# Encoder block: chunked attention, memory attention, pooling, gated merge, feed-forward

A Trainium2 kernel in raw Bass, and a series of changes to it. Each change is traced through the code, then its result is given.

The kernel runs five engine programs side by side, ordered only by counting semaphores. The sync engine streams weights in chunks through two raw buffers; the Scalar engine writes a rounded high part and the Vector engine the remainder, so that each product with a streamed weight is built from three matmuls by `three`. Rows are normalised with gains held on all partitions, transposed on the Tensor engine through PSUM banks 4 to 7, and projected step by step, while GpSimd computes the inverse roots and the pooling windows. Attention units, gates and merges are interleaved with those steps. The output projection, second norm and feed-forward part follow, with each row block of the output and down projections accumulating in its own PSUM pair.

## The inputs

The reference program's inputs, by name, type and shape:

~~~text
x: float32 [1, 512, 1024]
mem: float32 [1, 256, 1024]
norm_mix_pre: float32 [1, 1024]
norm_mix_post: float32 [1, 1024]
norm_mem: float32 [1, 1024]
w_in: float32 [1, 1024, 5376]
rel_bias: float32 [32, 16]
attn_sinks: float32 [1, 16]
w_mem_kv: float32 [1, 1024, 1024]
w_pool_map: float32 [1, 4, 128, 128]
pool_scale: float32 [1, 512]
w_branch_a: float32 [1, 1024, 1024]
w_branch_x: float32 [1, 512, 1024]
w_branch_p: float32 [1, 512, 1024]
w_out: float32 [1, 1024, 1024]
norm_ffn_pre: float32 [1, 1024]
norm_ffn_post: float32 [1, 1024]
w_ffn_gate: float32 [1, 1024, 2816]
w_ffn_up: float32 [1, 1024, 2816]
w_ffn_down: float32 [1, 2816, 1024]
~~~

## The kernel

This version passes the check below. Parts that the changes do not touch are left out, as marked.

~~~python
import math
from contextlib import ExitStack
import numpy as np
import concourse.bass as bass
from concourse import mybir
F32 = mybir.dt.float32
F32R = mybir.dt.float32r
BF16 = mybir.dt.bfloat16
ALU = mybir.AluOpType
ACT = mybir.ActivationFunctionType
AX_X = mybir.AxisListType.X
P = 128
SEQ, D, N_MEM = 512, 1024, 256
TT, MT, KT = SEQ // P, N_MEM // P, D // P
CHUNK = 64
NC_ = SEQ // CHUNK
A_HEADS, HD, GROUPS = 16, 64, 2
KEYS = 2 * CHUNK
X_HEADS = 4
POOL_WINDOWS = (2, 4, 8, 16)
PAD = 16
D_FF = 2816
FT = D_FF // P
EPS = 1e-6
A_SCALE = float(HD) ** -0.5
X_SCALE = float(P) ** -0.5
REL_BUCKETS = 32
K_COL = A_HEADS * HD
V_COL = K_COL + P
QX_COL = V_COL + P
PIN_COL = QX_COL + X_HEADS * P
GATE_COL = PIN_COL + 4 * P
A_UNITS = GROUPS * NC_
X_UNITS = X_HEADS * 2
UNITS = A_UNITS + X_UNITS
KB = 1024
PAIR_OF = (2, 0, 1, 3)
WARM_UP = (36, 4, 2, 24)
EARLY = 3
TAIL = 8
def bucket_ranges():
    rel = np.arange(-(KEYS - 1), CHUNK)[::-1]
    nb, n = REL_BUCKETS // 2, np.abs(rel)
    exact = nb // 2
    large = exact + (np.log(np.maximum(n, 1) / exact) / np.log(KEYS / exact) * (nb - exact)).astype(np.int32)
    ids = (rel > 0) * nb + np.where(n < exact, n, np.minimum(large, nb - 1))
    cuts = [0] + [i for i in range(1, len(ids)) if ids[i] != ids[i - 1]] + [len(ids)]
    return [(a, b, int(ids[a])) for a, b in zip(cuts, cuts[1:])]
def plan():
    steps = [[("mem", h)] for h in range(2 * X_HEADS)]
    steps += [[("k", 0)], [("v", 0)]]
    steps += [[("q", j)] for j in range(8)]
    steps += [[("qx", h)] for h in range(X_HEADS)]
    steps += [[("pin", g)] for g in range(4)]
    def gates(jp):
        return [[("gate", 6 * jp + 2 * b + i)] for b in range(3) for i in range(2)]
    def merge(jp):
        a = [[("a", 2 * jp)], [("a", 2 * jp + 1)]]
        return a + [[("p", j), ("x", j)] for j in (2 * jp, 2 * jp + 1)]
# ... lines 60 to 72 left out
def encoder_block(nc, x, mem, g_mix_pre, g_mix_post, g_mem, w_in, rel_bias, sinks, w_mem_kv, w_pool_map,
# ... lines 74 to 76 left out
    NS = len(steps)
# ... lines 78 to 84 left out
    for t in tiles:
        d = copied_no if t[0] in copied_kinds else merged_no
        d[t] = len(d) + 1
    def ap(t, offset, pattern):
        return bass.AP(t.tensor, t.offset + offset, pattern)
    def row_bcast(v, n=D):
        return ap(v, 0, [[0, P], [1, n]])
    BASE = 16512
    def sb(name, kb, shape, dt=F32):
        return nc.alloc_sbuf_tensor_at(name, shape, dt, offset=BASE + int(kb * KB))
# ... lines 95 to 127 left out
    out_at = [40, 48, 56, 64, 72, 80, 88, 196]
    wo_hi = [sb(f"wo_hi{k}", a, [P, D], F32R) for k, a in enumerate(out_at)]
    wo_lo = [sb(f"wo_lo{k}", a + 4, [P, D], F32R) for k, a in enumerate(out_at)]
    x1 = sb("x1", 128, [P, TT, D])
    g_post_b = sb("g_post_b", 144, [P, D])
# ... lines 133 to 136 left out
    silu = [sb(f"silu{i}", 180 + 2 * i, [P, SEQ]) for i in range(2)]
    prod = [sb(f"prod{i}", 184 + 2 * i, [P, SEQ]) for i in range(2)]
    down_at = [188, 16, 24, 32, 196, 148, 156, 164, 172]
    ND = len(down_at)
    wd_hi = [sb(f"wd_hi{k}", a, [P, D], F32R) for k, a in enumerate(down_at)]
    wd_lo = [sb(f"wd_lo{k}", a + 4, [P, D], F32R) for k, a in enumerate(down_at)]
    w_map = sb("w_map", 204, [P, 4, P])
    square1 = sb("square1", 204, [P, D], BF16)
    ident = sb("ident", 206, [P, P])
    small_at = [206.5]
    def small(name, shape):
        t = sb(name, small_at[0], shape)
        small_at[0] += 32 * math.ceil(4 * int(np.prod(shape[1:])) / 32) / KB
        return t
    sink = small("sink", [P, GROUPS, 4])
    scale_p = small("scale_p", [P, 4])
    inv_count = small("inv_count", [P, PAD])
    minus_half, warm = small("minus_half", [P, 1]), small("warm", [P, 1])
    part_meansq = small("part_meansq", [P, 26])
# ... lines 156 to 164 left out
    rel_dram = nc.dram_tensor("rel_scratch", [A_HEADS, 192], F32, kind="Internal").ap()
    NORM_MEM, NORM_X, NORM_MIX, NORM_POST = 0, MT, MT + TT, MT + 3 * TT
    norm_parts = [1] * NORM_MIX + [2, 1] * TT + [2] * TT
    norm_part = [sum(norm_parts[:n]) for n in range(len(norm_parts))]
    with ExitStack() as ctx:
        pair = [ctx.enter_context(nc.psum_tensor(f"pair{i}", [P, 2, SEQ], F32)) for i in range(4)]
        def bk(i):
            return pair[i // 2][:, i % 2, :]
        def row_banks(t):
            return pair[PAIR_OF[t]][:, :, :].rearrange("p a b -> p (a b)")
        def row_bank(t, h):
            return bk(2 * PAIR_OF[t] + h)
        scores = pair[2]
        def sem(name):
            return ctx.enter_context(nc.semaphore(name))
        raw_in = [sem(f"raw_in{i}") for i in range(2)]
        mem_loaded = [sem(f"mem_loaded{i}") for i in range(MT)]
        x_loaded = [sem(f"x_loaded{i}") for i in range(TT)]
        x_again = [sem(f"x_again{i}") for i in range(TT)]
        gain_loaded = {n: sem(f"gain_{n}") for n in ("mem", "pre", "post", "ffn_pre", "ffn_post")}
        rel_loaded, rel_built, rel_saved, bias_loaded = (sem(n) for n in ("rel_loaded", "rel_built", "rel_saved", "bias_loaded"))
        smalls_loaded = sem("smalls_loaded")
        consts_ready, pads_ready, warmed = sem("consts_ready"), sem("pads_ready"), sem("warmed")
        pool_chain, vec_chain = sem("pool_chain"), sem("vec_chain")
        weights_hi, weights_split = sem("weights_hi"), sem("weights_split")
        squares_summed, rstd_ready = sem("squares_summed"), sem("rstd_ready")
        rows_normed, rows_turned, turned_hi, turned_split = (sem(n) for n in ("rows_normed", "rows_turned", "turned_hi", "turned_split"))
        tile_full, tile_copied, tile_merged = sem("tile_full"), sem("tile_copied"), sem("tile_merged")
        scores_full, scores_read, neg_max_ready, exps_done = (sem(n) for n in ("scores_full", "scores_read", "neg_max_ready", "exps_done"))
        probs_ready, probs_turned, probsT_ready = (sem(n) for n in ("probs_ready", "probs_turned", "probsT_ready"))
        o_full, o_hi_done, o_split = sem("o_full"), sem("o_hi_done"), sem("o_split")
        pool_diff_ready, map_hi_done = sem("pool_diff_ready"), sem("map_hi_done")
        sigmoid_ready, mixed_ready, mrg_hi_done, mrg_split = (sem(n) for n in ("sigmoid_ready", "mixed_ready", "mrg_hi_done", "mrg_split"))
        out_full, rows_gained, x1_ready = sem("out_full"), sem("rows_gained"), sem("x1_ready")
        ffn_full, silu_ready, prod_ready, f_hi_done, f_split = (sem(n) for n in ("ffn_full", "silu_ready", "prod_ready", "f_hi_done", "f_split"))
        down_used, down_full, result_ready, stored = (sem(n) for n in ("down_used", "down_full", "result_ready", "stored"))
        w_in_v = w_in.rearrange("(k p) n -> p k n", p=P)
        w_mem_v = w_mem_kv.rearrange("(k p) n -> p k n", p=P)
# ... lines 203 to 225 left out
        def raw_view(s):
            r = raw[s // 2 % 2]
            if stream[s][0] in ("out", "down"):
                return r[:, s % 2, :]
            return r[:, :, :].rearrange("p a (k c) -> p (a k) c", c=2 * P)[:, :, P * (s % 2):P * (s % 2) + P]
        def split_at(s):
            kind, n = stream[s]
            if kind == "step":
                return w_hi[n % 3][:, :, :], w_lo[n % 3][:, :, :]
            if kind == "ffn":
                return w_hi[n % 4][:, :, :], w_lo[n % 4][:, :, :]
            if kind == "out":
                return wo_hi[n][:, :], wo_lo[n][:, :]
            return wd_hi[n % ND][:, :], wd_lo[n % ND][:, :]
        def wait_split_free(eng, s):
# ... lines 241 to 260 left out
            elif kind == "down":
                eng.wait_ge(down_used, n - ND + 1)
        def split_hi(eng, s):
            if s % 2 == 0:
                eng.wait_ge(raw_in[s // 2 % 2], 32 * (s // 4 + 1))
            wait_split_free(eng, s)
            eng.activation(split_at(s)[0], raw_view(s), ACT.Copy).then_inc(weights_hi, 1)
        def split_lo(eng, s):
            eng.wait_ge(weights_hi, s + 1)
            hi, lo = split_at(s)
            eng.tensor_tensor(lo, raw_view(s), hi.bitcast(F32), ALU.subtract).then_inc(weights_split, 1)
        def stream_upto(step):
            return at_stream[("step", min(step + 2, NS - 1))] + 1
        def unit_of(u):
            if u < A_UNITS:
                return "a", u // NC_, u % NC_
            return "x", (u - A_UNITS) // 2, (u - A_UNITS) % 2
        def o_at(u, hi):
            kind, a, b = unit_of(u)
            if kind == "a":
                return (oa_hi if hi else oa_lo)[:, 4 * a:4 * a + 4, CHUNK * b:CHUNK * b + CHUNK]
            return (ox_hi if hi else ox_lo)[:, a, 2 * P * b:2 * P * b + 2 * P]
        def o_psum(u):
            v = bk(7)[:, 0:2 * P]
            return v.rearrange("p (j q) -> p j q", j=4) if u < A_UNITS else v
        def turned_at(e, hi):
            t, h = (e // 2, e % 2) if e < 2 * MT else (e // 2 - MT, e % 2)
            dst = ((memT_hi, memT_lo) if e < 2 * MT else (hT_hi, hT_lo))[0 if hi else 1]
            return dst[:, 4 * h:4 * h + 4, P * t:P * t + P]
        def as4(v):
            return v.rearrange("p (j q) -> p j q", j=4)
        E_MEM, E_X = 2 * MT, 2 * MT + 2 * TT
        E_MV, E_V = E_X + 2, E_X + 4
        block = ctx.enter_context(nc.Block())
        @block.sync
        def _(sp):
            chunks = len(stream) // 2
            def load_chunk(c):
                if c >= 2:
                    sp.wait_ge(weights_split, 2 * c - 2)
                for h, src in enumerate(chunk_halves(stream[2 * c])):
                    dst = raw[c % 2][:, h, :]
                    if len(src.shape) == 3:
                        dst = dst.rearrange("p (k n) -> p k n", k=4)
                    sp.dma_start(dst, src).then_inc(raw_in[c % 2], 16)
            for m in range(MT):
                sp.dma_start(mem_in[:, m, :], mem[P * m:P * m + P, :]).then_inc(mem_loaded[m], 16)
            sp.dma_start(g_mem_b[:, :], row_bcast(g_mem)).then_inc(gain_loaded["mem"], 16)
            load_chunk(0)
            load_chunk(1)
            sp.dma_start(g_mix_pre_b[:, :], row_bcast(g_mix_pre)).then_inc(gain_loaded["pre"], 16)
            for t in range(TT):
                sp.dma_start(x_in[:, t, :], x[P * t:P * t + P, :]).then_inc(x_loaded[t], 16)
            for half in range(2):
                sp.dma_start(sink[64 * half:64 * half + 64, :, :], ap(sinks, 8 * half, [[0, 64], [4, 2], [1, 4]]))\
                  .then_inc(smalls_loaded, 16)
            sp.dma_start(scale_p[:, :], pool_scale).then_inc(smalls_loaded, 16)
            for c in range(2, 6):
                load_chunk(c)
            sp.dma_start(w_map[:, :, :], w_pool_map.rearrange("g c d -> c g d")).then_inc(smalls_loaded, 16)
            sp.wait_ge(rel_built, 1)
            sp.dma_start(rel_dram, rel_row[:, :]).then_inc(rel_saved, 16)
            for i in range(4 * GROUPS):
                if i % 3 == 0:
                    load_chunk(6 + i // 3)
                if i == 0:
                    sp.wait_ge(rel_saved, 16)
                g, pr = divmod(i, 4)
                for half in range(2):
                    head = 8 * g + 4 * (pr % 2) + pr // 2 + 2 * half
                    sp.dma_start(bias_back[64 * half:64 * half + 64, g, pr, :],
                                 ap(rel_dram, 192 * head, [[1, CHUNK], [1, KEYS]])).then_inc(bias_loaded, 16)
            last_out = at_stream[("out", KT - 1)] // 2
            for c in range(9, chunks):
                load_chunk(c)
                if c == last_out:
                    sp.wait_ge(tile_full, len(tiles))
                    for t in range(TT):
                        sp.dma_start(x1[:, t, :], x[P * t:P * t + P, :]).then_inc(x_again[t], 16)
                    sp.dma_start(g_post_b[:, :], row_bcast(g_mix_post)).then_inc(gain_loaded["post"], 16)
                    sp.dma_start(g_ffn_pre_b[:, :], row_bcast(g_ffn_pre)).then_inc(gain_loaded["ffn_pre"], 16)
                if c == at_stream[("ffn", 20)] // 2:
                    sp.wait_ge(x1_ready, TT)
                    sp.dma_start(g_post_b[:, :], row_bcast(g_ffn_post)).then_inc(gain_loaded["ffn_post"], 16)
            for t in range(TT):
                for h in range(2):
                    sp.wait_ge(result_ready, 2 * t + h + 1)
                    sp.dma_start(out[P * t:P * t + P, 512 * h:512 * h + 512], x1[:, t, 512 * h:512 * h + 512])\
                      .then_inc(stored, 16)
            sp.wait_ge(stored, 32 * TT)
        @block.gpsimd
        def _(pool):
            pool.memset(ident[:, :], 0.0).then_inc(pool_chain, 1)
            pool.memset(minus_half[:, :], -0.5).then_inc(consts_ready, 1)
            for i in range(PAD):
                pool.memset(inv_count[:, i:i + 1], 1.0 / (i + 1)).then_inc(consts_ready, 1)
            pool.wait_ge(pool_chain, 1)
            pool.affine_select(out=ident[:, :], in_=ident[:, :], compare_op=ALU.not_equal, fill=1.0, base=0,
                               pattern=[[-1, P]], channel_multiplier=1).then_inc(consts_ready, 1)
            pool.memset(k_dup[:, :, 0:CHUNK], 0.0).then_inc(pads_ready, 1)
            pool.memset(vT[:, 0:CHUNK], 0.0).then_inc(pads_ready, 1)
            pool.wait_ge(consts_ready, PAD + 2)
            chain = [1]
            def link(ins):
                chain[0] += 1
                ins.then_inc(pool_chain, 1)
                pool.wait_ge(pool_chain, chain[0])
            def inverse_rms(n):
                c = norm_part[n]
                pool.wait_ge(squares_summed, c + 1)
                link(pool.tensor_scalar(meansq[:, n:n + 1], part_meansq[:, c:c + 1], 1.0, EPS, ALU.mult, ALU.add))
                if norm_parts[n] == 2:
                    pool.wait_ge(squares_summed, c + 2)
                    link(pool.tensor_tensor(meansq[:, n:n + 1], meansq[:, n:n + 1], part_meansq[:, c + 1:c + 2], ALU.add))
                pool.tensor_tensor(rstd[:, n:n + 1], meansq[:, n:n + 1], minus_half[:, :], ALU.pow)\
                    .then_inc(rstd_ready, 1)
            for n in range(MT + TT):
                inverse_rms(n)
            pool.wait_ge(rows_turned, E_V)
            for i in range(4):
                pool.memset(pooled[i][:, 0:PAD], 0.0).then_inc(pads_ready, 1)
            pool.wait_ge(pads_ready, 6)
            for g, w in enumerate(POOL_WINDOWS):
                src = pooled[g % 2]
                pool.wait_ge(tile_copied, copied_no[("pin", g)])
                if g >= 1:
                    pool.wait_ge(tile_full, tile_no[("map", g - 1)] + 1)
                cur, d, n = src, 1, 0
                while d < w:
                    nxt = pooled[2 + n % 2]
                    link(pool.tensor_tensor(nxt[:, PAD:], cur[:, PAD:], cur[:, PAD - d:PAD + SEQ - d], ALU.add))
                    cur, d, n = nxt, 2 * d, n + 1
                diff = pooled[2 + n % 2]
                link(pool.tensor_scalar(diff[:, PAD:], cur[:, PAD:], 1.0 / w, 0.0, ALU.mult, ALU.add))
                link(pool.tensor_tensor(diff[:, PAD:PAD + w - 1], cur[:, PAD:PAD + w - 1], inv_count[:, 0:w - 1], ALU.mult))
                pool.tensor_tensor(diff[:, PAD:], diff[:, PAD:], src[:, PAD:], ALU.subtract).then_inc(pool_diff_ready, 1)
            for n in range(NORM_MIX, NORM_MIX + 3 * TT):
                inverse_rms(n)
        def diff_at(g):
            return pooled[2 + (g + 1) % 2]
        @block.scalar
        def _(act):
            act.dma_start(relT[:, :], rel_bias).then_inc(rel_loaded, 16)
            act.wait_ge(consts_ready, 1)
            act.activation(warm[:, :], minus_half[:, :], ACT.Square).then_inc(warmed, 1)
            def mean_square(src, n, scratch, h=0):
                c = norm_part[n] + h
                act.activation(scratch, src, ACT.Square, scale=1.0 / math.sqrt(D),
                               accum_out=part_meansq[:, c:c + 1]).then_inc(squares_summed, 1)
                act.wait_ge(squares_summed, c + 1)
            def turn_hi(e):
                act.wait_ge(rows_turned, e + 1)
                act.activation(turned_at(e, True), as4(bk(4 + e % 4)), ACT.Copy).then_inc(turned_hi, 1)
            def probsT_copy(u):
                act.wait_ge(probs_turned, u + 1)
                if u >= 1:
                    act.wait_ge(o_full, u)
                act.activation(probsT[:, :, :], as4(bk(6)), ACT.Copy).then_inc(probsT_ready, 1)
            def exps(u):
                kind, a, b = unit_of(u)
# ... lines 421 to 435 left out
            def o_hi(u):
                act.wait_ge(o_full, u + 1)
                act.activation(o_at(u, True), o_psum(u), ACT.Copy).then_inc(o_hi_done, 1)
            def take(t):
                kind, i = t
# ... lines 441 to 443 left out
                if kind == "mem":
                    dst = mk[:, i, :] if i < X_HEADS else mvT[:, i - X_HEADS, :]
                    act.activation(dst, src[:, 0:N_MEM], ACT.Copy).then_inc(tile_copied, 1)
                elif kind == "k":
                    act.wait_ge(pads_ready, 2)
# ... lines 449 to 465 left out
                elif kind == "gate":
                    if i >= 12:
                        act.wait_ge(mrg_split, 2 * (i // 6) - 2)
                    act.activation(gates[:, i % 12, :], src, ACT.Copy).then_inc(tile_copied, 1)
                elif kind == "map":
                    act.activation(op_hi[:, i, :], src, ACT.Copy, scale=scale_p[:, i:i + 1]).then_inc(map_hi_done, 1)
            def sigmoids(j):
                for b in range(3):
                    i = 6 * (j // 2) + 2 * b + j % 2
                    act.wait_ge(tile_copied, copied_no[("gate", i)])
                    v = gates[:, i % 12, :]
                    act.activation(v, v, ACT.Sigmoid).then_inc(sigmoid_ready, 1)
            def merged_hi(j):
                act.wait_ge(mixed_ready, j + 1)
                act.activation(mrg_hi[:, j, :], mixed[j % 2][:, :], ACT.Copy).then_inc(mrg_hi_done, 1)
            for m in range(MT):
                act.wait_ge(mem_loaded[m], 16)
                mean_square(mem_in[:, m, :], NORM_MEM + m, square0[:, :])
            for m in range(MT):
                for h in range(2):
                    turn_hi(2 * m + h)
                split_hi(act, m)
            done = 2
            for s in range(NS):
                u = s - UNIT0
                if s < TT:
                    act.wait_ge(x_loaded[s], 16)
                    mean_square(x_in[:, s, :], NORM_X + s, square0[:, :])
                if 0 <= u - 2 < UNITS:
                    o_hi(u - 2)
                if s >= 2 and steps[s - 2][0][0] == "p":
                    merged_hi(steps[s - 2][0][1])
                while done < stream_upto(s):
                    split_hi(act, done)
                    done += 1
                if 0 <= u - 1 < UNITS:
# ... lines 502 to 515 left out
            def h2_hi(t):
                for h in range(2):
                    act.wait_ge(rows_turned, E_V + 2 * t + h + 1)
                    act.activation(h2T_hi[:, 4 * h:4 * h + 4, P * t:P * t + P], as4(row_bank(t, h)), ACT.Copy)\
                        .then_inc(turned_hi, 1)
# ... lines 521 to 538 left out
            for e in range(2 * FT):
# ... lines 540 to 543 left out
                if i < 2:
                    if f >= 1:
                        act.wait_ge(prod_ready, 2 * f - 1 + i)
                    act.activation(silu[i][:, :], bk(i), ACT.Silu).then_inc(silu_ready, 1)
                else:
                    n = 2 * f + i - 2
                    act.wait_ge(prod_ready, n + 1)
                    act.activation(f_hi[:, n, :], prod[i - 2][:, :], ACT.Copy).then_inc(f_hi_done, 1)
            while done < len(stream):
                split_hi(act, done)
                done += 1
            for t in range(TT):
                for h in range(2):
                    act.wait_ge(down_full, 2 * t + h + 1)
                    mean_square(row_bank(t, h), NORM_POST + t, square1[:, 0:512], h)
        @block.vector
        def _(dve):
            chain = [0]
            def link(ins):
                chain[0] += 1
                ins.then_inc(vec_chain, 1)
                dve.wait_ge(vec_chain, chain[0])
            def norm_rows(dst, src, n, gain):
                dve.wait_ge(rstd_ready, n + 1)
                dve.scalar_tensor_tensor(out=dst, in0=src, scalar=rstd[:, n:n + 1], in1=gain, op0=ALU.mult,
                                         op1=ALU.mult).then_inc(rows_normed, 1)
            def turn_lo(e):
                dve.wait_ge(turned_hi, e + 1)
                dve.tensor_tensor(turned_at(e, False), as4(bk(4 + e % 4)), turned_at(e, True).bitcast(F32),
                                  ALU.subtract).then_inc(turned_split, 1)
            def maxima(u):
                kind, a, b = unit_of(u)
                pr, mx = probs[u % 2], row_max[u % 2]
                dve.wait_ge(scores_full, u + 1)
                if kind == "a":
                    if u == 0:
                        dve.wait_ge(bias_loaded, 16 * 16)
                        v = bias_back[:, :, :, :]
                        back = bass.AP(v.tensor, v.offset + KEYS - 1, [list(v.ap[0]), [KEYS, 4 * GROUPS], [-1, KEYS]])
                        link(dve.tensor_copy(bias[:, :, :, :].rearrange("p g a k -> p (g a) k"), back))
                        dve.wait_ge(smalls_loaded, 16 * 4)
# ... lines 585 to 615 left out
            def o_lo(u):
                dve.wait_ge(o_hi_done, u + 1)
                dve.tensor_tensor(o_at(u, False), o_psum(u), o_at(u, True).bitcast(F32), ALU.subtract)\
                   .then_inc(o_split, 1)
            def map_lo(g):
                dve.wait_ge(map_hi_done, g + 1)
                dve.scalar_tensor_tensor(out=op_lo[:, g, :], in0=bk(tile_no[("map", g)] % 4), scalar=scale_p[:, g:g + 1],
                                         in1=op_hi[:, g, :].bitcast(F32), op0=ALU.mult, op1=ALU.subtract)\
                   .then_inc(tile_merged, 1)
            def merge(t):
# ... lines 626 to 630 left out
                dve.wait_ge(sigmoid_ready, 3 * j + 3)
                if kind == "p" and j >= 1:
                    dve.wait_ge(mixed_ready, j)
                dst = mixed[j % 2] if kind == "a" else part
                dve.tensor_tensor(dst[:, :], bk(n % 4), gate, ALU.mult).then_inc(tile_merged, 1)
                dve.wait_ge(tile_merged, merged_no[t])
                if kind != "a":
                    ins = dve.tensor_tensor(mixed[j % 2][:, :], mixed[j % 2][:, :], part[:, :], ALU.add)
                    if kind == "p":
                        link(ins)
                    else:
                        ins.then_inc(mixed_ready, 1)
            def merged_lo(j):
                dve.wait_ge(mrg_hi_done, j + 1)
                dve.tensor_tensor(mrg_lo[:, j, :], mixed[j % 2][:, :], mrg_hi[:, j, :].bitcast(F32), ALU.subtract)\
                   .then_inc(mrg_split, 1)
                dve.wait_ge(mrg_split, j + 1)
            dve.wait_ge(gain_loaded["mem"], 16)
            for m in range(MT):
                norm_rows(mem_in[:, m, :], mem_in[:, m, :], NORM_MEM + m, g_mem_b[:, :])
            for m in range(MT):
                for h in range(2):
                    turn_lo(2 * m + h)
                split_lo(dve, m)
            dve.wait_ge(gain_loaded["pre"], 16)
            done = 2
            for s in range(NS):
                u = s - UNIT0
                if 0 <= u - 2 < UNITS:
                    o_lo(u - 2)
                if s >= 2 and steps[s - 2][0][0] == "p":
                    merged_lo(steps[s - 2][0][1])
                if 0 <= u < UNITS:
                    maxima(u)
                while done < stream_upto(s):
                    split_lo(dve, done)
                    done += 1
                if s < TT:
                    norm_rows(x_in[:, s, :], x_in[:, s, :], NORM_X + s, g_mix_pre_b[:, :])
                if s >= 1:
                    for t in steps[s - 1]:
# ... lines 672 to 686 left out
                if s == 11:
                    for e in range(E_X, E_V):
# ... lines 689 to 691 left out
                        else:
                            dst = v_c[:, 4 * (e - E_MV):4 * (e - E_MV) + 4, :]
                        dve.tensor_copy(dst, as4(bk(4 + e % 4))).then_inc(turned_split, 1)
                if 0 <= u < UNITS:
                    normalise(u)
# ... lines 697 to 700 left out
            def gained(t, h, n, number):
                dve.wait_ge(squares_summed, norm_part[n] + h + 1)
                dve.tensor_tensor(y[t % 2][:, 512 * h:512 * h + 512], row_bank(t, h),
                                  g_post_b[:, 512 * h:512 * h + 512], ALU.mult).then_inc(rows_gained, 1)
                dve.wait_ge(rows_gained, number)
            def add_rows(t, n, lo, hi):
                return dve.scalar_tensor_tensor(out=x1[:, t, lo:hi], in0=y[t % 2][:, lo:hi], scalar=rstd[:, n:n + 1],
                                                in1=x1[:, t, lo:hi], op0=ALU.mult, op1=ALU.add)
            def h2_lo(t):
                for h in range(2):
                    dve.wait_ge(turned_hi, E_X + 2 * t + h + 1)
                    dst = (slice(None), slice(4 * h, 4 * h + 4), slice(P * t, P * t + P))
                    dve.tensor_tensor(h2T_lo[dst], as4(row_bank(t, h)), h2T_hi[dst].bitcast(F32), ALU.subtract)\
                       .then_inc(turned_split, 1)
            while done < at_stream[("ffn", 0)]:
                split_lo(dve, done)
                done += 1
            dve.wait_ge(gain_loaded["post"], 16)
            dve.wait_ge(gain_loaded["ffn_pre"], 16)
            for t in range(TT):
                if t >= 1:
# ... lines 722 to 736 left out
            for e in range(2 * FT):
                f, i = divmod(e, 4)
                dve.wait_ge(ffn_full, e + 1)
                if i >= 2:
                    n = 2 * f + i - 2
                    dve.wait_ge(silu_ready, n + 1)
                    dve.tensor_tensor(prod[i - 2][:, :], silu[i - 2][:, :], bk(i), ALU.mult).then_inc(prod_ready, 1)
                split_lo(dve, done)
                done += 1
# ... lines 746 to 750 left out
            while done < len(stream):
                split_lo(dve, done)
                done += 1
            dve.wait_ge(gain_loaded["ffn_post"], 16)
            for t in range(TT):
                if t >= 2:
# ... lines 757 to 763 left out
        def _(pe):
            def three(dst, whi, wlo, xhi, xlo, first, last, swap=False):
                pairs = [(whi, xhi), (whi, xlo), (wlo, xhi)]
                if swap:
                    pairs = [(xhi, whi), (xhi, wlo), (xlo, whi)]
                for n, (a, b) in enumerate(pairs):
                    ins = pe.matmul(dst, a, b, start=first and n == 0, stop=last and n == 2)
                return ins
            def turn_to(dst, src):
                for i in range(4):
                    ins = pe.transpose(dst[:, P * i:P * i + P], src[:, P * i:P * i + P], ident[:, :])
                ins.then_inc(rows_turned, 1)
            def turn_rows(src, e):
                pe.wait_ge(rows_normed, e // 2 + 1)
                if E_MEM <= e:
                    pe.wait_ge(turned_split, e - 3)
                turn_to(bk(4 + e % 4), src)
            def tile(t, s, midway=None):
# ... lines 782 to 790 left out
                if kind == "map":
                    pe.wait_ge(pool_diff_ready, i + 1)
                    pe.matmul(dst, w_map[:, i, :], diff_at(i)[:, PAD:], start=True, stop=True).then_inc(tile_full, 1)
                    return
                whi, wlo = w_hi[s % 3], w_lo[s % 3]
# ... lines 796 to 802 left out
                if kind == "mem" and i == 0:
                    pe.wait_ge(turned_split, E_MEM)
                if kind == "k":
                    pe.wait_ge(turned_split, E_X)
# ... lines 807 to 839 left out
            def unit_turn(u):
                pe.wait_ge(probs_ready, u + 1)
                if u >= 1:
                    pe.wait_ge(probsT_ready, u)
                for i in range(4):
                    dst = i if u < A_UNITS else 2 * (i % 2) + i // 2
                    ins = pe.transpose(bk(6)[:, P * dst:P * dst + P], probs[u % 2][:, i, :], ident[:, :])
                ins.then_inc(probs_turned, 1)
            def unit_out(u):
# ... lines 849 to 852 left out
                if kind == "a":
                    for half in range(2):
                        ins = pe.matmul(bk(7)[64 * half:64 * half + 64, 0:2 * P], v_c[:, b, 64 * a:64 * a + 64],
                                        probsT[:, 2 * half:2 * half + 2, :], start=True, stop=True)
                else:
                    for m in range(MT):
                        ins = pe.matmul(bk(7)[:, 0:2 * P], mv[:, m, a, :], probsT[:, 2 * m:2 * m + 2, :],
                                        start=(m == 0), stop=(m == MT - 1))
                ins.then_inc(o_full, 1)
            def warm_up(n, bank):
                for _ in range(n):
                    pe.transpose(bk(bank)[:, 0:P], ident[:, :], ident[:, :])
            pe.wait_ge(consts_ready, PAD + 2)
            warm_up(WARM_UP[0], 7)
            for m in range(MT):
                warm_up(WARM_UP[1 + m], 7)
                for h in range(2):
                    turn_rows(mem_in[:, m, 512 * h:512 * h + 512], 2 * m + h)
            warm_up(WARM_UP[1 + MT], 3)
            for s in range(NS):
                u = s - UNIT0
                if 0 <= u < UNITS:
                    unit_scores(u)
                midway = (lambda: unit_turn(u - 1)) if 0 <= u - 1 < UNITS else None
                for t in steps[s]:
                    tile(t, s, midway)
                    midway = None
                if 0 <= u - 1 < UNITS:
                    unit_out(u - 1)
                if s < TT:
                    for h in range(2):
                        turn_rows(x_in[:, s, 512 * h:512 * h + 512], E_MEM + 2 * s + h)
                if s == 10:
                    pe.wait_ge(tile_copied, copied_no[("v", 0)])
                    for m in range(MT):
                        e = E_X + m
                        pe.wait_ge(turned_split, e - 3)
# ... lines 890 to 892 left out
                    for half in range(2):
                        e = E_MV + half
                        pe.wait_ge(turned_split, e - 3)
                        for i in range(4):
                            c = 4 * half + i
                            ins = pe.transpose(bk(4 + e % 4)[:, P * i:P * i + P], vT[:, CHUNK * c:CHUNK * c + P], ident[:, :])
                        ins.then_inc(rows_turned, 1)
            def turn_h2(t):
                pe.wait_ge(rows_normed, MT + TT + t + 1)
                for h in range(2):
                    turn_to(row_bank(t, h), y[t % 2][:, 512 * h:512 * h + 512])
            for t in range(TT):
                if t == 1:
                    pe.wait_ge(tile_merged, merged_no[tiles[-1]])
                for k in range(KT):
                    if t == 0:
                        pe.wait_ge(weights_split, at_stream[("out", k)] + 1)
                        pe.wait_ge(mrg_split, k + 1)
                    for h in range(2):
                        ins = three(row_bank(t, h), wo_hi[k][:, 512 * h:512 * h + 512], wo_lo[k][:, 512 * h:512 * h + 512],
                                    mrg_hi[:, k, P * t:P * t + P], mrg_lo[:, k, P * t:P * t + P],
                                    k == 0, k == KT - 1, swap=True)
                    if t >= 1 and k == 6:
                        turn_h2(t - 1)
                ins.then_inc(out_full, 1)
            def ffn_part(e, lo, hi):
                for k in range(KT):
                    ins = three(bk(e % 4)[:, lo:hi], w_hi[e % 4][:, k, :], w_lo[e % 4][:, k, :],
                                h2T_hi[:, k, lo:hi], h2T_lo[:, k, lo:hi], k == 0, k == KT - 1)
                return ins
            for e in range(EARLY):
                if e == EARLY - 1:
                    turn_h2(TT - 1)
                pe.wait_ge(weights_split, at_stream[("ffn", e)] + 1)
                pe.wait_ge(turned_split, E_V + 6)
                ffn_part(e, 0, 3 * P)
            pe.wait_ge(turned_split, E_V + 8)
            for e in range(EARLY):
                ffn_part(e, 3 * P, SEQ).then_inc(ffn_full, 1)
            for e in range(EARLY, 2 * FT):
                f, i = divmod(e, 4)
                pe.wait_ge(weights_split, at_stream[("ffn", e)] + 1)
                if f >= 1:
                    pe.wait_ge(silu_ready if i < 2 else prod_ready, 2 * f - 1 + i % 2)
                ffn_part(e, 0, SEQ).then_inc(ffn_full, 1)
            def down(t, k, halves=(0, 1)):
                s = k % ND
                for h in halves:
                    ins = three(row_bank(t, h), wd_hi[s][:, 512 * h:512 * h + 512], wd_lo[s][:, 512 * h:512 * h + 512],
                                f_hi[:, k, P * t:P * t + P], f_lo[:, k, P * t:P * t + P],
                                k == 0, k == FT - 1, swap=True)
                return ins
            pe.wait_ge(turned_split, E_V + 8)
# ... lines 946 to 962 left out
_INS = ["x", "mem", "norm_mix_pre", "norm_mix_post", "norm_mem", "w_in", "rel_bias", "attn_sinks", "w_mem_kv",
        "w_pool_map", "pool_scale", "w_branch_a", "w_branch_x", "w_branch_p", "w_out", "norm_ffn_pre",
        "norm_ffn_post", "w_ffn_gate", "w_ffn_up", "w_ffn_down"]
def kernel(**inputs):
    import concourse.bacc as bacc
    from concourse.bass_utils import run_bass_kernel_spmd
    nc = bacc.Bacc("TRN2", target_bir_lowering=False, num_devices=1)
    arrays, args = {}, []
    for name in _INS:
        a = np.ascontiguousarray(inputs[name])
        if name != "rel_bias":
            a = a[0]
        if name == "rel_bias":
            a = a.T
        elif name == "pool_scale":
            a = a.reshape(4, P).T
        elif name == "attn_sinks":
            a = a.reshape(GROUPS, 2, 2, 2).transpose(2, 0, 3, 1)
        a = np.ascontiguousarray(a)
        arrays[f"in_{name}"] = a
        args.append(nc.dram_tensor(f"in_{name}", a.shape, mybir.dt.from_np(a.dtype), kind="ExternalInput").ap())
    result = nc.dram_tensor("result", (SEQ, D), F32, kind="ExternalOutput").ap()
    encoder_block(nc, *args, result)
    r = run_bass_kernel_spmd(nc, [arrays], core_ids=[0])
    return r.results[0]["result"].reshape(1, SEQ, D)
~~~

## The check

Each version is built for the chip and then run in the instruction-level simulator with its race detector on. The run must end, and the outputs must be finite and agree with the reference within bounds. A version can fail by a data race (a PSUM bank conflict among them), a semaphore race, a deadlock, NaN or inf, wrong values, a read of memory that it has not written, or a refusal by the build. The simulator fills memory that was never written with NaN and refuses most reads of bytes that still belong to an earlier tile.

## Change 1, to the kernel above

~~~diff
--- before.py
+++ after.py
@@ -912,7 +912,7 @@
                         ins = three(row_bank(t, h), wo_hi[k][:, 512 * h:512 * h + 512], wo_lo[k][:, 512 * h:512 * h + 512],
                                     mrg_hi[:, k, P * t:P * t + P], mrg_lo[:, k, P * t:P * t + P],
                                     k == 0, k == KT - 1, swap=True)
-                    if t >= 1 and k == 6:
+                    if t >= 1 and k == 5:
                         turn_h2(t - 1)
                 ins.then_inc(out_full, 1)
             def ffn_part(e, lo, hi):
@@ -921,11 +921,10 @@
                                 h2T_hi[:, k, lo:hi], h2T_lo[:, k, lo:hi], k == 0, k == KT - 1)
                 return ins
             for e in range(EARLY):
-                if e == EARLY - 1:
-                    turn_h2(TT - 1)
                 pe.wait_ge(weights_split, at_stream[("ffn", e)] + 1)
                 pe.wait_ge(turned_split, E_V + 6)
                 ffn_part(e, 0, 3 * P)
+            turn_h2(TT - 1)
             pe.wait_ge(turned_split, E_V + 8)
             for e in range(EARLY):
                 ffn_part(e, 3 * P, SEQ).then_inc(ffn_full, 1)
@@ -974,8 +973,8 @@
             a = a[0]
         if name == "rel_bias":
             a = a.T
-        elif name == "pool_scale":
-            a = a.reshape(4, P).T
+        elif name in ("pool_scale", "norm_mem", "norm_mix_pre", "norm_ffn_pre"):
+            a = a.reshape(-1, P).T
         elif name == "attn_sinks":
             a = a.reshape(GROUPS, 2, 2, 2).transpose(2, 0, 3, 1)
         a = np.ascontiguousarray(a)
~~~

The change issues `turn_h2(t - 1)` after k = 5, moves `turn_h2(TT - 1)` behind the `EARLY` loop, and makes the host store three norm gains as `[P, 8]` transposes. Two things are to be checked: whether everything the `EARLY` loop waits for is reached before `turn_h2(TT - 1)` is issued, and whether `row_bcast` still reads those gains in column order.

`pe.wait_ge(turned_split, E_V + 6)` asks for six halves beyond `E_V`. `h2_lo` adds two per row block, and blocks 0, 1 and 2 are turned by `turn_h2(t - 1)` at t = 1, 2 and 3. Block 3 supplies counts 7 and 8, needed only by `pe.wait_ge(turned_split, E_V + 8)` behind the moved call. The `weights_split` waits count weight splits, and `split_lo` reads no turned rows; where the Vector engine issues the first three `ffn` splits is in lines left out. `turn_h2(TT - 1)` writes banks 6 and 7 while `ffn_part` for e = 0 to 2 writes banks 0 to 2, so the move alters no computed number.

On the host, `a.reshape(-1, P).T` is [128, 8], and the contiguous copy stores gain 128k + p at flat position 8p + k. `row_bcast` still reads `[[0, P], [1, n]]`, positions 0 to 1023 in order. Column i therefore receives gain 128(i % 8) + i // 8; only columns 0 and 1023 keep their own.

`w_in_v` and `w_mem_v` keep the feature order `(k p)`, so nothing undoes the permutation. `norm_rows` scales the memory and x rows with the wrong gains, and all projections inherit wrong values.

Verdict: it gives wrong values.

Result: the version gave wrong values.

~~~text
output 0 (1, 512, 1024): relative error 9.769e-02 (under 2e-2 is asked for); farthest at (0, 441, 157): -65.2002944946289 for -16.290067672729492
~~~

## Change 2, to the kernel above

~~~diff
--- before.py
+++ after.py
@@ -35,7 +35,7 @@
 UNITS = A_UNITS + X_UNITS
 KB = 1024
 PAIR_OF = (2, 0, 1, 3)
-WARM_UP = (36, 4, 2, 24)
+WARM_UP = (8, 4, 4, 12)
 EARLY = 3
 TAIL = 8
 def bucket_ranges():
@@ -143,6 +143,8 @@
     w_map = sb("w_map", 204, [P, 4, P])
     square1 = sb("square1", 204, [P, D], BF16)
     ident = sb("ident", 206, [P, P])
+    gain_row = [sb(f"gain_row{i}", 188 + 4 * i, [1, D]) for i in range(2)]
+    ones_row = sb("ones_row", 196, [1, P])
     small_at = [206.5]
     def small(name, shape):
         t = sb(name, small_at[0], shape)
@@ -186,6 +188,7 @@
         smalls_loaded = sem("smalls_loaded")
         consts_ready, pads_ready, warmed = sem("consts_ready"), sem("pads_ready"), sem("warmed")
         pool_chain, vec_chain = sem("pool_chain"), sem("vec_chain")
+        ones_ready, gain_spread, gain_copied = sem("ones_ready"), sem("gain_spread"), sem("gain_copied")
         weights_hi, weights_split = sem("weights_hi"), sem("weights_split")
         squares_summed, rstd_ready = sem("squares_summed"), sem("rstd_ready")
         rows_normed, rows_turned, turned_hi, turned_split = (sem(n) for n in ("rows_normed", "rows_turned", "turned_hi", "turned_split"))
@@ -305,10 +308,8 @@
                     sp.dma_start(dst, src).then_inc(raw_in[c % 2], 16)
             for m in range(MT):
                 sp.dma_start(mem_in[:, m, :], mem[P * m:P * m + P, :]).then_inc(mem_loaded[m], 16)
-            sp.dma_start(g_mem_b[:, :], row_bcast(g_mem)).then_inc(gain_loaded["mem"], 16)
             load_chunk(0)
             load_chunk(1)
-            sp.dma_start(g_mix_pre_b[:, :], row_bcast(g_mix_pre)).then_inc(gain_loaded["pre"], 16)
             for t in range(TT):
                 sp.dma_start(x_in[:, t, :], x[P * t:P * t + P, :]).then_inc(x_loaded[t], 16)
             for half in range(2):
@@ -351,6 +352,7 @@
         @block.gpsimd
         def _(pool):
             pool.memset(ident[:, :], 0.0).then_inc(pool_chain, 1)
+            pool.memset(ones_row[:, :], 1.0).then_inc(ones_ready, 1)
             pool.memset(minus_half[:, :], -0.5).then_inc(consts_ready, 1)
             for i in range(PAD):
                 pool.memset(inv_count[:, i:i + 1], 1.0 / (i + 1)).then_inc(consts_ready, 1)
@@ -400,6 +402,8 @@
             return pooled[2 + (g + 1) % 2]
         @block.scalar
         def _(act):
+            for i, (name, g) in enumerate((("mem", g_mem), ("pre", g_mix_pre))):
+                act.dma_start(gain_row[i][:, :], ap(g, 0, [[D, 1], [1, D]])).then_inc(gain_loaded[name], 16)
             act.dma_start(relT[:, :], rel_bias).then_inc(rel_loaded, 16)
             act.wait_ge(consts_ready, 1)
             act.activation(warm[:, :], minus_half[:, :], ACT.Square).then_inc(warmed, 1)
@@ -481,10 +485,10 @@
             for m in range(MT):
                 act.wait_ge(mem_loaded[m], 16)
                 mean_square(mem_in[:, m, :], NORM_MEM + m, square0[:, :])
-            for m in range(MT):
-                for h in range(2):
-                    turn_hi(2 * m + h)
-                split_hi(act, m)
+            split_hi(act, 0)
+            for e in range(E_MEM):
+                turn_hi(e)
+            split_hi(act, 1)
             done = 2
             for s in range(NS):
                 u = s - UNIT0
@@ -563,6 +567,10 @@
                 chain[0] += 1
                 ins.then_inc(vec_chain, 1)
                 dve.wait_ge(vec_chain, chain[0])
+            def copy_gain(i, dst):
+                dve.wait_ge(gain_spread, i + 1)
+                dve.tensor_copy(dst, pair[i][:, :, :].rearrange("p a b -> p (a b)")).then_inc(gain_copied, 1)
+                dve.wait_ge(gain_copied, i + 1)
             def norm_rows(dst, src, n, gain):
                 dve.wait_ge(rstd_ready, n + 1)
                 dve.scalar_tensor_tensor(out=dst, in0=src, scalar=rstd[:, n:n + 1], in1=gain, op0=ALU.mult,
@@ -645,14 +653,14 @@
                 dve.tensor_tensor(mrg_lo[:, j, :], mixed[j % 2][:, :], mrg_hi[:, j, :].bitcast(F32), ALU.subtract)\
                    .then_inc(mrg_split, 1)
                 dve.wait_ge(mrg_split, j + 1)
-            dve.wait_ge(gain_loaded["mem"], 16)
+            copy_gain(0, g_mem_b[:, :])
+            copy_gain(1, g_mix_pre_b[:, :])
             for m in range(MT):
                 norm_rows(mem_in[:, m, :], mem_in[:, m, :], NORM_MEM + m, g_mem_b[:, :])
-            for m in range(MT):
-                for h in range(2):
-                    turn_lo(2 * m + h)
-                split_lo(dve, m)
-            dve.wait_ge(gain_loaded["pre"], 16)
+            split_lo(dve, 0)
+            for e in range(E_MEM):
+                turn_lo(e)
+            split_lo(dve, 1)
             done = 2
             for s in range(NS):
                 u = s - UNIT0
@@ -859,16 +867,23 @@
                         ins = pe.matmul(bk(7)[:, 0:2 * P], mv[:, m, a, :], probsT[:, 2 * m:2 * m + 2, :],
                                         start=(m == 0), stop=(m == MT - 1))
                 ins.then_inc(o_full, 1)
-            def warm_up(n, bank):
+            def warm_up(n):
                 for _ in range(n):
-                    pe.transpose(bk(bank)[:, 0:P], ident[:, :], ident[:, :])
+                    pe.transpose(bk(3)[:, 0:P], ident[:, :], ident[:, :])
             pe.wait_ge(consts_ready, PAD + 2)
-            warm_up(WARM_UP[0], 7)
+            pe.wait_ge(ones_ready, 1)
+            warm_up(WARM_UP[0])
+            for i, name in enumerate(("mem", "pre")):
+                pe.wait_ge(gain_loaded[name], 16)
+                for h in range(2):
+                    ins = pe.matmul(bk(2 * i + h), ones_row[:, :], gain_row[i][:, 512 * h:512 * h + 512],
+                                    start=True, stop=True)
+                ins.then_inc(gain_spread, 1)
             for m in range(MT):
-                warm_up(WARM_UP[1 + m], 7)
+                warm_up(WARM_UP[1 + m])
                 for h in range(2):
                     turn_rows(mem_in[:, m, 512 * h:512 * h + 512], 2 * m + h)
-            warm_up(WARM_UP[1 + MT], 3)
+            warm_up(WARM_UP[1 + MT])
             for s in range(NS):
                 u = s - UNIT0
                 if 0 <= u < UNITS:
@@ -912,7 +927,7 @@
                         ins = three(row_bank(t, h), wo_hi[k][:, 512 * h:512 * h + 512], wo_lo[k][:, 512 * h:512 * h + 512],
                                     mrg_hi[:, k, P * t:P * t + P], mrg_lo[:, k, P * t:P * t + P],
                                     k == 0, k == KT - 1, swap=True)
-                    if t >= 1 and k == 6:
+                    if t >= 1 and k == 5:
                         turn_h2(t - 1)
                 ins.then_inc(out_full, 1)
             def ffn_part(e, lo, hi):
~~~

The change loads two gains as single rows, spreads them over partitions by matmul into `pair[0]` and `pair[1]`, copies them out on the Vector engine, and sends every warm-up transpose to `bk(3)`. Two things are to be checked: whether `gain_row` and `ones_row` occupy bytes no other live tensor uses, and whether `copy_gain` has read `pair[1]` before any later `warm_up` writes `bk(3)`.

`gain_row` takes 188 to 196 KB and `ones_row` the first 512 bytes at 196. Of the printed tensors, `prod[1]` ends at 188; `wd_hi[0]`, `wd_lo[0]`, `wd_hi[4]` and `wo_hi[7]` share these bytes. The `out` and `down` splits that fill them are issued after `turn_hi(0)`, whose `rows_turned` increment comes from a transpose queued behind the gain matmuls. The rows have been read by then.

`pair[1]` is banks 2 and 3, and `copy_gain(1, ...)` reads both once `gain_spread` is 2. The last gain matmul gives that count. The next Tensor engine work is `warm_up(WARM_UP[1])` at m = 0: four transposes into `bk(3)[:, 0:P]`, with no wait in front. The first wait after them is in `turn_rows`, on `rows_normed` 1, which the Vector engine gives only after both copies.

The four transposes and the copy thus run unordered on bank 3, all quadrants. The Trainium skill's page "PSUM — Partial Sum Buffer" says such accesses are not arbitrated and the reader can get wrong data. This is a data race.

Verdict: it fails with a data race.

Result: the version failed with a data race.

~~~text
PsumBankConflict: PSUM bank conflict (core 0): DVE READ(pair1) and the earlier PE WRITE(pair1) both use PSUM bank 3, partitions 0-31, and nothing orders them: the earlier instruction is PE instruction #16 and engine DVE is only synchronized with PE instructions through #12. Two engines may not access one 2048-byte PSUM bank within the same 32-partition quadrant at the same time, reads included and whether or not their bytes overlap (here partitions 0-127 on PE and 0-127 on DVE): the bank is one single-ported RAM per partition and the hardware does not arbitrate. On trn2 the NEFF runs to completion and NRT reports TRAINIUM_NC_ERROR_TYPE_PSUM_COLLISION (NRT_EXEC_COMPLETED_WITH_ERR, code 1004), a colliding read can return corrupted data and a colliding Activation or DVE write is mostly dropped; measured for every pairing of a PE write, an Activation read or write and a DVE read or write in one block, clean across quadrants and across banks. Order the two with a semaphore wait, or put them on different banks. (neuron-cc's scheduler fences such pairs, in a pass concourse does not run; Tile serializes the accesses to each PSUM bank.)
[cut]
~~~

## Change 3, to the kernel above

This one passes the check and is taken as given; some later changes start from it.

~~~diff
--- before.py
+++ after.py
@@ -35,7 +35,7 @@
 UNITS = A_UNITS + X_UNITS
 KB = 1024
 PAIR_OF = (2, 0, 1, 3)
-WARM_UP = (36, 4, 2, 24)
+WARM_UP = (8, 4, 4, 12)
 EARLY = 3
 TAIL = 8
 def bucket_ranges():
@@ -143,6 +143,8 @@
     w_map = sb("w_map", 204, [P, 4, P])
     square1 = sb("square1", 204, [P, D], BF16)
     ident = sb("ident", 206, [P, P])
+    gain_row = [sb(f"gain_row{i}", 188 + 4 * i, [1, D]) for i in range(2)]
+    ones_row = sb("ones_row", 196, [1, P])
     small_at = [206.5]
     def small(name, shape):
         t = sb(name, small_at[0], shape)
@@ -186,6 +188,7 @@
         smalls_loaded = sem("smalls_loaded")
         consts_ready, pads_ready, warmed = sem("consts_ready"), sem("pads_ready"), sem("warmed")
         pool_chain, vec_chain = sem("pool_chain"), sem("vec_chain")
+        ones_ready, gain_spread, gain_copied = sem("ones_ready"), sem("gain_spread"), sem("gain_copied")
         weights_hi, weights_split = sem("weights_hi"), sem("weights_split")
         squares_summed, rstd_ready = sem("squares_summed"), sem("rstd_ready")
         rows_normed, rows_turned, turned_hi, turned_split = (sem(n) for n in ("rows_normed", "rows_turned", "turned_hi", "turned_split"))
@@ -305,10 +308,8 @@
                     sp.dma_start(dst, src).then_inc(raw_in[c % 2], 16)
             for m in range(MT):
                 sp.dma_start(mem_in[:, m, :], mem[P * m:P * m + P, :]).then_inc(mem_loaded[m], 16)
-            sp.dma_start(g_mem_b[:, :], row_bcast(g_mem)).then_inc(gain_loaded["mem"], 16)
             load_chunk(0)
             load_chunk(1)
-            sp.dma_start(g_mix_pre_b[:, :], row_bcast(g_mix_pre)).then_inc(gain_loaded["pre"], 16)
             for t in range(TT):
                 sp.dma_start(x_in[:, t, :], x[P * t:P * t + P, :]).then_inc(x_loaded[t], 16)
             for half in range(2):
@@ -351,6 +352,7 @@
         @block.gpsimd
         def _(pool):
             pool.memset(ident[:, :], 0.0).then_inc(pool_chain, 1)
+            pool.memset(ones_row[:, :], 1.0).then_inc(ones_ready, 1)
             pool.memset(minus_half[:, :], -0.5).then_inc(consts_ready, 1)
             for i in range(PAD):
                 pool.memset(inv_count[:, i:i + 1], 1.0 / (i + 1)).then_inc(consts_ready, 1)
@@ -400,6 +402,8 @@
             return pooled[2 + (g + 1) % 2]
         @block.scalar
         def _(act):
+            for i, (name, g) in enumerate((("mem", g_mem), ("pre", g_mix_pre))):
+                act.dma_start(gain_row[i][:, :], ap(g, 0, [[D, 1], [1, D]])).then_inc(gain_loaded[name], 16)
             act.dma_start(relT[:, :], rel_bias).then_inc(rel_loaded, 16)
             act.wait_ge(consts_ready, 1)
             act.activation(warm[:, :], minus_half[:, :], ACT.Square).then_inc(warmed, 1)
@@ -481,10 +485,10 @@
             for m in range(MT):
                 act.wait_ge(mem_loaded[m], 16)
                 mean_square(mem_in[:, m, :], NORM_MEM + m, square0[:, :])
-            for m in range(MT):
-                for h in range(2):
-                    turn_hi(2 * m + h)
-                split_hi(act, m)
+            split_hi(act, 0)
+            for e in range(E_MEM):
+                turn_hi(e)
+            split_hi(act, 1)
             done = 2
             for s in range(NS):
                 u = s - UNIT0
@@ -563,6 +567,10 @@
                 chain[0] += 1
                 ins.then_inc(vec_chain, 1)
                 dve.wait_ge(vec_chain, chain[0])
+            def copy_gain(i, dst):
+                dve.wait_ge(gain_spread, i + 1)
+                dve.tensor_copy(dst, pair[i][:, :, :].rearrange("p a b -> p (a b)")).then_inc(gain_copied, 1)
+                dve.wait_ge(gain_copied, i + 1)
             def norm_rows(dst, src, n, gain):
                 dve.wait_ge(rstd_ready, n + 1)
                 dve.scalar_tensor_tensor(out=dst, in0=src, scalar=rstd[:, n:n + 1], in1=gain, op0=ALU.mult,
@@ -645,14 +653,14 @@
                 dve.tensor_tensor(mrg_lo[:, j, :], mixed[j % 2][:, :], mrg_hi[:, j, :].bitcast(F32), ALU.subtract)\
                    .then_inc(mrg_split, 1)
                 dve.wait_ge(mrg_split, j + 1)
-            dve.wait_ge(gain_loaded["mem"], 16)
+            copy_gain(0, g_mem_b[:, :])
+            copy_gain(1, g_mix_pre_b[:, :])
             for m in range(MT):
                 norm_rows(mem_in[:, m, :], mem_in[:, m, :], NORM_MEM + m, g_mem_b[:, :])
-            for m in range(MT):
-                for h in range(2):
-                    turn_lo(2 * m + h)
-                split_lo(dve, m)
-            dve.wait_ge(gain_loaded["pre"], 16)
+            split_lo(dve, 0)
+            for e in range(E_MEM):
+                turn_lo(e)
+            split_lo(dve, 1)
             done = 2
             for s in range(NS):
                 u = s - UNIT0
@@ -863,11 +871,19 @@
                 for _ in range(n):
                     pe.transpose(bk(bank)[:, 0:P], ident[:, :], ident[:, :])
             pe.wait_ge(consts_ready, PAD + 2)
+            pe.wait_ge(ones_ready, 1)
             warm_up(WARM_UP[0], 7)
+            for i, name in enumerate(("mem", "pre")):
+                pe.wait_ge(gain_loaded[name], 16)
+                for h in range(2):
+                    ins = pe.matmul(bk(2 * i + h), ones_row[:, :], gain_row[i][:, 512 * h:512 * h + 512],
+                                    start=True, stop=True)
+                ins.then_inc(gain_spread, 1)
             for m in range(MT):
                 warm_up(WARM_UP[1 + m], 7)
                 for h in range(2):
                     turn_rows(mem_in[:, m, 512 * h:512 * h + 512], 2 * m + h)
+            pe.wait_ge(gain_copied, 2)
             warm_up(WARM_UP[1 + MT], 3)
             for s in range(NS):
                 u = s - UNIT0
@@ -912,7 +928,7 @@
                         ins = three(row_bank(t, h), wo_hi[k][:, 512 * h:512 * h + 512], wo_lo[k][:, 512 * h:512 * h + 512],
                                     mrg_hi[:, k, P * t:P * t + P], mrg_lo[:, k, P * t:P * t + P],
                                     k == 0, k == KT - 1, swap=True)
-                    if t >= 1 and k == 6:
+                    if t >= 1 and k == 5:
                         turn_h2(t - 1)
                 ins.then_inc(out_full, 1)
             def ffn_part(e, lo, hi):
~~~

## Change 4, on top of change 3

~~~diff
--- before.py
+++ after.py
@@ -653,14 +653,14 @@
                 dve.tensor_tensor(mrg_lo[:, j, :], mixed[j % 2][:, :], mrg_hi[:, j, :].bitcast(F32), ALU.subtract)\
                    .then_inc(mrg_split, 1)
                 dve.wait_ge(mrg_split, j + 1)
-            copy_gain(0, g_mem_b[:, :])
-            copy_gain(1, g_mix_pre_b[:, :])
+            dve.wait_ge(gain_loaded["mem"], 16)
             for m in range(MT):
                 norm_rows(mem_in[:, m, :], mem_in[:, m, :], NORM_MEM + m, g_mem_b[:, :])
-            split_lo(dve, 0)
-            for e in range(E_MEM):
-                turn_lo(e)
-            split_lo(dve, 1)
+            for m in range(MT):
+                for h in range(2):
+                    turn_lo(2 * m + h)
+                split_lo(dve, m)
+            dve.wait_ge(gain_loaded["pre"], 16)
             done = 2
             for s in range(NS):
                 u = s - UNIT0
~~~

The change removes both `copy_gain` calls from the Vector engine, restores its waits on `gain_loaded`, and restores its earlier order of turns and splits. Two things are to be checked: whether `g_mem_b` and `g_mix_pre_b` are written before `norm_rows` reads them, and whether `gain_copied` still reaches the count that the Tensor engine waits for.

In the version it starts from, `copy_gain(0, g_mem_b[:, :])` and `copy_gain(1, g_mix_pre_b[:, :])` are the writers of the two gain tensors; the broadcast loads are gone from the sync engine. The diff removes both calls and puts no writer back. The restored `dve.wait_ge(gain_loaded["mem"], 16)` is met by the Scalar engine's load into `gain_row[0]`, a different tensor on one partition. The wait passes, and the first `norm_rows` reads `g_mem_b[:, :]` on 128 partitions as `in1`, with nothing yet stored there. `g_mix_pre_b` is in the same state for the x rows.

`gain_copied` is incremented only inside `copy_gain`, which is now never called, so its count stays 0. The Tensor engine still holds `pe.wait_ge(gain_copied, 2)`, a second fault that would stop it for good. That wait stands behind all four memory turns, and the first of these needs `rows_normed` 1 from the very `norm_rows` that reads `g_mem_b`. The read of unwritten memory is therefore met first.

Verdict: it reads memory that it has not written, or goes out of bounds.

Result: the version read memory that it had not written, or went out of bounds.

~~~text
RuntimeError: Attempt to read data for sbuf tensor g_mem_b_83 (id: 40) accessed memory that's uninitialized
~~~

## Change 5, on top of change 3

~~~diff
--- before.py
+++ after.py
@@ -883,7 +883,6 @@
                 warm_up(WARM_UP[1 + m], 7)
                 for h in range(2):
                     turn_rows(mem_in[:, m, 512 * h:512 * h + 512], 2 * m + h)
-            pe.wait_ge(gain_copied, 2)
             warm_up(WARM_UP[1 + MT], 3)
             for s in range(NS):
                 u = s - UNIT0
@@ -928,7 +927,7 @@
                         ins = three(row_bank(t, h), wo_hi[k][:, 512 * h:512 * h + 512], wo_lo[k][:, 512 * h:512 * h + 512],
                                     mrg_hi[:, k, P * t:P * t + P], mrg_lo[:, k, P * t:P * t + P],
                                     k == 0, k == KT - 1, swap=True)
-                    if t >= 1 and k == 5:
+                    if t >= 1 and k == 6:
                         turn_h2(t - 1)
                 ins.then_inc(out_full, 1)
             def ffn_part(e, lo, hi):
~~~

The change drops the Tensor engine's wait on `gain_copied` ahead of the last `warm_up` and issues `turn_h2(t - 1)` after k = 6. Two things are to be checked: whether the `rows_normed` waits in `turn_rows` already order both `copy_gain` reads before `bk(3)` is rewritten, and whether `row_bank(t - 1, h)` is free and `y` complete when `turn_h2` runs.

After the gain matmuls the Tensor engine writes only bank 7 until `turn_rows` for e = 0, which waits for `rows_normed` 1. On the Vector engine, `copy_gain(0, ...)` and `copy_gain(1, ...)` each end in `dve.wait_ge(gain_copied, i + 1)`, and the first `norm_rows` is issued behind both. A `rows_normed` count of 1 therefore means `gain_copied` has reached 2 and banks 0 to 3 have been read. `warm_up(WARM_UP[1 + MT], 3)` stands behind e = 3, which needed count 2, so bank 3 is free without the dropped wait.

`turn_h2(t - 1)` carries its own wait: `rows_normed` at 2 + 4 + t, the norm that completes block t - 1 in `y`. `gained` reads `row_bank` only after the squares of that half are summed, and waits for `rows_gained` before the Vector engine goes on. For t of 1 or more, no wait stands between k = 5 and k = 6; those matmuls write pair `PAIR_OF[t]`, distinct from `PAIR_OF[t - 1]`. The call still precedes this block's `out_full`, so `y` is not handed on early.

Verdict: it passes the check.

Result: the version passed the check.

## Change 6, on top of change 5

~~~diff
--- before.py
+++ after.py
@@ -308,8 +308,10 @@
                     sp.dma_start(dst, src).then_inc(raw_in[c % 2], 16)
             for m in range(MT):
                 sp.dma_start(mem_in[:, m, :], mem[P * m:P * m + P, :]).then_inc(mem_loaded[m], 16)
+            sp.dma_start(g_mem_b[:, :], row_bcast(g_mem)).then_inc(gain_loaded["mem"], 16)
             load_chunk(0)
             load_chunk(1)
+            sp.dma_start(g_mix_pre_b[:, :], row_bcast(g_mix_pre)).then_inc(gain_loaded["pre"], 16)
             for t in range(TT):
                 sp.dma_start(x_in[:, t, :], x[P * t:P * t + P, :]).then_inc(x_loaded[t], 16)
             for half in range(2):
@@ -653,14 +655,14 @@
                 dve.tensor_tensor(mrg_lo[:, j, :], mixed[j % 2][:, :], mrg_hi[:, j, :].bitcast(F32), ALU.subtract)\
                    .then_inc(mrg_split, 1)
                 dve.wait_ge(mrg_split, j + 1)
-            copy_gain(0, g_mem_b[:, :])
-            copy_gain(1, g_mix_pre_b[:, :])
+            dve.wait_ge(gain_loaded["mem"], 16)
             for m in range(MT):
                 norm_rows(mem_in[:, m, :], mem_in[:, m, :], NORM_MEM + m, g_mem_b[:, :])
-            split_lo(dve, 0)
-            for e in range(E_MEM):
-                turn_lo(e)
-            split_lo(dve, 1)
+            for m in range(MT):
+                for h in range(2):
+                    turn_lo(2 * m + h)
+                split_lo(dve, m)
+            dve.wait_ge(gain_loaded["pre"], 16)
             done = 2
             for s in range(NS):
                 u = s - UNIT0
@@ -871,14 +873,7 @@
                 for _ in range(n):
                     pe.transpose(bk(bank)[:, 0:P], ident[:, :], ident[:, :])
             pe.wait_ge(consts_ready, PAD + 2)
-            pe.wait_ge(ones_ready, 1)
             warm_up(WARM_UP[0], 7)
-            for i, name in enumerate(("mem", "pre")):
-                pe.wait_ge(gain_loaded[name], 16)
-                for h in range(2):
-                    ins = pe.matmul(bk(2 * i + h), ones_row[:, :], gain_row[i][:, 512 * h:512 * h + 512],
-                                    start=True, stop=True)
-                ins.then_inc(gain_spread, 1)
             for m in range(MT):
                 warm_up(WARM_UP[1 + m], 7)
                 for h in range(2):
~~~

The change restores the broadcast loads of `g_mem_b` and `g_mix_pre_b`, removes the gain matmuls and `copy_gain` calls, and keeps the Scalar engine's `gain_row` loads. Two things are to be checked: whether the Vector engine's restored order of turns and splits fits the Scalar engine's without a circular wait, and whether 16 on each `gain_loaded` semaphore proves that the broadcast has landed.

The Vector engine now runs turns 0 and 1, split 0, turns 2 and 3, split 1; the Scalar engine runs split 0, turns 0 to 3, split 1. `turn_lo(e)` waits for `turned_hi` and `split_lo` for `weights_hi`, both given by the Scalar engine. In this stretch `turn_hi` waits for `rows_turned`, and `turn_rows` with e below 4 waits only for `rows_normed`, which is complete before the turns. Nothing printed there waits back on `turned_split`, so no circle closes.

`gain_loaded["mem"]` now has two sources. The Scalar engine's load of `gain_row[0]` adds 16, and the sync engine's broadcast into `g_mem_b` adds 16, for a total of 32. `dve.wait_ge(gain_loaded["mem"], 16)` can be met by the first alone; nothing orders the two loads. The Trainium skill's page "DMA: Bandwidth & Descriptors" adds that engines of two DMAs sharing a semaphore can fill one count together.

The wait therefore does not prove that `g_mem_b` has landed before `norm_rows` reads it, on the chip either. `gain_loaded["pre"]` has the same fault, but its wait comes after the memory rows.

Verdict: it fails with a semaphore race.

Result: the version failed with a semaphore race.

~~~text
SemaphoreRace: DVE (I-1663) waits for semaphore $112 gain_mem >= 16, which can be met by Activation (I-619) (incremented it to 16) and also by SP (I-177) (incremented it to 32): on hardware the wait may pass after either.
~~~
